# A change to a kernel

A Trainium2 kernel in raw Bass. Each change is traced through the code before it is run; then its result is given, and at the end why.

## The inputs

From the reference program:

~~~python
D_MODEL = 1024
BATCH = 1
SEQ = 256
DEPTH = 1
CTX_LEN = 256
GRID_W = 64
EPS = 1e-6
ATT_HEADS = 8
ATT_KV_HEADS = 2
ATT_GROUP = ATT_HEADS // ATT_KV_HEADS
HEAD_DIM = 128
ROPE_PAIRS_PER_AXIS = HEAD_DIM // 4
ROPE_THETA = 10000.0
Q_BLOCK = 128
GLA_HEADS = 4
GLA_DK = 64
GLA_DV = 128
GLA_RANK = 16
GLA_TAU = 16.0
GLA_CHUNK = 64
HY_WIDTH = 512
HY_ORDER = 2
HY_BANDS = 16
HY_EMB = 1 + 2 * HY_BANDS
HY_FFN = 64
HY_DECAY_SLOW = -math.log(1e-2) / 1.5
HY_DECAY_FAST = -math.log(1e-2) / 0.3
N_EXPERTS = 16
N_GROUPS = 4
EXPERTS_PER_GROUP = N_EXPERTS // N_GROUPS
TOP_K = 2
D_EXPERT = 512
N_BRANCH = 3
ATT_Q_W = ATT_HEADS * HEAD_DIM
ATT_KV_W = ATT_KV_HEADS * HEAD_DIM
GLA_K_W = GLA_HEADS * GLA_DK
GLA_V_W = GLA_HEADS * GLA_DV
KV_SPLITS = (ATT_KV_W, ATT_KV_W, GLA_K_W, GLA_V_W, 2 * GLA_RANK)
REST_SPLITS = (ATT_Q_W, GLA_K_W, GLA_V_W, 3 * HY_WIDTH, N_BRANCH * D_MODEL)
N_KV_COLS = sum(KV_SPLITS)
N_IN = N_KV_COLS + sum(REST_SPLITS)
DEPTH_2 = 2
PLE_DIM = 256
def setup_inputs(seed=0):
    out = dict(first_inputs(seed))
    for name, value in second_inputs(seed + 1).items():
        if name != "x":
            out[name + "_2"] = value
    return out
def setup_inputs(seed=0):
    import zlib
    import numpy as np
    out = dict(_drawn_inputs(seed))
    spreads = {}
    factors = {'q_norm_g': 8.0,
     'k_norm_g': 8.0,
     'gla_ba': 8.0,
     'gla_norm_g': 5.134,
     'hy_conv_b': 4.454,
     'hy_pos_b1': 8.0,
     'hy_sin_freq': 8.0,
     'hy_pos_b2': 5.719,
     'hy_decay': 2.85,
     'ab_q_norm_2': 8.0,
     'ab_kv_norm_2': 8.0,
     'c_subln_2': 8.0,
     'ffn_conv_b_2': 8.0}
    for name, (base, spread) in spreads.items():
        noise = np.random.default_rng([zlib.crc32(name.encode()), seed]).standard_normal(out[name].shape)
        drawn = base * np.exp(spread * noise) if base else spread * noise
        out[name] = jnp.asarray(drawn.astype(out[name].dtype))
    for name, factor in factors.items():
        out[name] = (out[name] * factor).astype(out[name].dtype)
    return out
~~~

## The kernel

This version passes the check below. Parts that the changes do not touch are left out, as marked.

~~~python
from collections import namedtuple
from contextlib import ExitStack
import math
import numpy as np
import concourse.bass as bass
from concourse import mybir
F32 = mybir.dt.float32
I32 = mybir.dt.int32
F32R = mybir.dt.float32r
ALU = mybir.AluOpType
ACT = mybir.ActivationFunctionType
AX = mybir.AxisListType
Piece = namedtuple("Piece", "src k0 nk c0 n raw place")
Held = namedtuple("Held", "hi lo n")
Op = namedtuple("Op", "hi lo ready")
NT = 256
EPS = 1e-6
EPSILONS = [1e-6, 1e-5]
# ... lines 19 to 24 stand in the diff
ARENA = 24320
MAGIC = 12582912.0
TWO_PI = 2 * math.pi
# ... lines 28 to 32 left out
S = (2, 3)
FFN_BLOCKS = [(0, 512), (512, 512), (1024, 512), (1536, 512), (2048, 512), (2560, 256)]
# ... lines 35 to 43 left out
def shape_constants():
# ... lines 45 to 66 left out
    ang = np.concatenate([(tok // 64).astype(f)[:, None] * inv, (tok % 64).astype(f)[:, None] * inv], axis=1)
    ang = np.repeat(ang, 2, axis=1).T.astype(np.float64)
    out |= {"cosx": np.cos(ang), "sinx": np.sin(ang)}
# ... lines 70 to 75 left out
        fq[b:b + 16, 1] = fb
    tn = np.stack([-(i / 256.0), -((i + 128) / 256.0)], axis=1)
# ... lines 78 to 85 stand in the diff
        n += out[k].shape[1]
    consts = np.concatenate([np.asarray(out[k], f) for k in small], axis=1)
# ... lines 88 to 98 left out
    gr = 2 * cos.T / 512
# ... lines 100 to 103 left out
    dft = np.concatenate([fwd, inv_t], axis=1).astype(f)
    q = np.arange(128)[:, None, None] + 128 * np.arange(2)[None, :, None]
    d = np.abs(q - np.arange(256)[None, None, :])
    count = (d <= 64) * 1.0 + (d % 4 == 0) + (d % 16 == 0)
    neg = np.where(count > 0, 0.0, -1e30)
    mask = np.concatenate([count.reshape(128, 512), neg.reshape(128, 512)], axis=1).astype(f)
# ... lines 110 to 113 left out
    return consts, at, dft, mask, np.ascontiguousarray(z.T.astype(f))
CONSTS, CAT, DFT, AMASK, POSEMB = shape_constants()
def wide(ap, n):
    return ap.unsqueeze(1).broadcast_to([ap.shape[0], n, ap.shape[1]])
# ... lines 118 to 130 stand in the diff
    def __init__(self, sem):
# ... lines 132 to 137 stand in the diff
        if not self.final and label not in self.value:
            return self.of(label[0]), 0, 0
        return self.of(label[0]), self.value[label], self.level[label]
    def bank(self, *label):
# ... lines 142 to 149 stand in the diff
        return self.cuts().index(i) % WS if i < len(self.stream) else 0
    def before(self, i):
        n = self.cuts().index(i)
        return self.cuts()[n - WS] if n >= WS else None
class Program:
    def __init__(self, book, eng):
        self.book, self.eng, self.seen = book, eng, {}
        self.pieces, self.ahead = lambda: 0, lambda level: None
    def up(self, *label, by=1):
        b, s = self.book, SHARED.get(label[0], label[0])
        b.count[s] = b.count.get(s, 0) + by
        b.value[label], b.level[label] = b.count[s], self.pieces()
        return b.of(label[0]), by
    def wait_ge(self, sem, value, level=0):
        self.ahead(level)
        if value > self.seen.get(id(sem), 0):
            self.seen[id(sem)] = value
            self.eng.wait_ge(sem, value)
# ... lines 168 to 172 left out
class Memory:
    def __init__(self, nc, ctx, D, out):
        self.D, self.out = D, out
        def sb(name, cols, dt=F32):
            return ctx.enter_context(nc.sbuf_tensor(name, [128, cols], dt))
        self.raw = [sb(f"raw{i}", PIECE) for i in range(RAW)]
        self.cut = [sb(f"cut{i}", 2 * PIECE, F32R) for i in range(WS)]
        self.cst = sb("cst", CONSTS.shape[1])
        self.vec = sb("vec", NV)
        self.XT = sb("XT", 2048)[:, :].rearrange("p (i n) -> p i n", i=2)
# ... lines 183 to 186 left out
        at = nc.sbuf_base
        self.arena = sb("arena", ARENA)
        self.pairs = nc.alloc_sbuf_tensor_at("pairs", [128, ARENA], F32R, offset=at)
        self.bank = [ctx.enter_context(nc.psum_tensor(f"bank{i}", [128, 512], F32)) for i in range(8)]
        self.stat_at = {}
        self.lay_out()
    def f(self, o, n, split=None):
        assert o + n <= ARENA
        ap = self.arena[:, o:o + n]
        return ap if split is None else ap.rearrange("p (a b) -> p a b", a=split)
# ... lines 197 to 203 left out
    def cols(self, name, n):
        if name not in self.stat_at:
            o = sum(k for _, k in self.stat_at.values())
            assert o + n <= 640
            self.stat_at[name] = (o, n)
        o, n = self.stat_at[name]
        return self.stat[:, o:o + n]
    def C(self, name):
        o, n = CAT[name]
        return self.cst[:, o:o + n]
    def vcol(self, name, i=0, n=1):
        return self.vec[:, VOFF[name] + i:VOFF[name] + i + n]
    def lay_out(self):
# ... lines 217 to 220 left out
        self.XC = f(5664, 2048, 2)
        self.HF = f(7712, 5120)
        self.DF = f(12832, 2560)
        self.DFf = self.DF[:, 0:1536].rearrange("p (k n) -> p k n", k=2)
        self.DFi = self.DF[:, 1536:2560].rearrange("p (k n) -> p k n", k=4)
        self.w3 = f(15392, 2048)
        self.dec = f(17440, 4096, 2)
        self.dcy = f(21536, 2048)
        self.hid = f(23584, 256)
# ... lines 230 to 239 stand in the diff
        self.YF = f(21536, 2048, 4)
        self.TP = f(23584, 512)
# ... lines 242 to 289 left out
        self.P = self.pairs[:, 20424:21192].rearrange("p (i n) -> p i n", i=2)
# ... lines 291 to 329 left out
def tensor_program(K, M, pe):
    P = Program(K, pe)
    at, up, C, D, bank = K.at, P.up, M.C, M.D, M.bank
    turn, held, taken, late, ahead = {}, {}, [0], [], [AHEAD]
    P.pieces = lambda: taken[0] + ahead[0]
    def mm(o, l, r, start, stop):
        return pe.matmul(o, l, r, start=start, stop=stop, skip_group_check=True)
# ... lines 337 to 340 left out
    def chain(o, sides):
        for i, (l, r) in enumerate(sides):
            last = mm(o, l, r, i == 0, i == len(sides) - 1)
        return last
    def turned(o, src):
        return pe.transpose(o, src, C("ident")[0:src.shape[0], 0:src.shape[0]])
    def claim(label, free, among=Q):
        turn[among] = turn.get(among, 0) + 1
        b = among[turn[among] % len(among)]
        if b in held:
            P.wait_ge(*at(*held[b]))
        held[b], K.banks[label] = free, b
        return bank[b]
    def take(src, k0, nk, c0, n, raw=False, place=None):
        i = taken[0]
        taken[0] += 1
        if not K.final and i == len(K.stream):
# ... lines 358 to 364 stand in the diff
        return Held(hi, lo, i)
    def leave(h, inst, *label):
        K.used[h.n] = label or ("used", h.n)
        inst.then_inc(*up(*K.used[h.n]))
    def group(name, m0, src, c0, nt, Xs, nk, free, width=128, banks=Q, hook=None):
        units = [(j, X) for j in range(nt) for X in Xs]
        n = nt * width
        per = min(PIECE // n, nk)
# ... lines 373 to 394 left out
    def project(name, src, c0, tiles, Xs, nk, free, width=128, banks=Q, hook=None):
# ... lines 396 to 416 left out
    def mod_columns():
        while late:
            c = late.pop(0)
            P.wait_ge(*K.load("cst"))
# ... lines 421 to 428 left out
    def mod_chunk(c):
        for k0 in (0, 4):
            h = take(D["w_mod"], k0, 4, 512 * c, 512)
            if k0 == 0:
                o = claim(("modrow", c), ("mrow", c), (1,))
            P.wait_ge(*at("sct"))
            for k in range(4):
                for i, x in enumerate((h.hi, h.lo)):
                    last = mm(o[:, :], M.sct[:, 4 * (k0 + k):4 * (k0 + k) + 128], x[:, k, :],
                              k0 + k == 0 and i == 0, k0 + k == 7 and i == 1)
            if k0:
                leave(h, last, "modrow", c)
            else:
                leave(h, last)
        mod_columns()
        if c not in (4, 5, 10, 11):
            late.append(c)
    def turn_block(key, src, among=Q, parts=1, name=None):
        outs = [claim(("tr", key, j), ("lo", name, j) if name else ("mo", key, j), among) for j in range(4)]
        for i in range(2) if parts == 1 else (0,):
            for j in range(4):
# ... lines 450 to 454 left out
                if i == 1 or parts == 2:
                    last.then_inc(*up("tr", key, j))
    def rows(key, w, X, nk, r0, tile, ready, first, last_, free, among, order, place=None, label=None):
# ... lines 458 to 473 left out
        if last_:
            pieces = [(take(w, r0 + k0, 2, 0, 1024, place=place), k0) for k0 in range(tail, nk, 2)]
            ahead[0] = 1
            for i, q in order:
# ... lines 478 to 483 left out
                else:
                    last.then_inc(*up("rw", key, i, q))
            ahead[0] = AHEAD
    def spread_row(c, among):
        o = claim(("gr", c), ("G", c), among)
        P.wait_ge(*K.load("brow", 1 + c // 8))
        P.wait_ge(*at("mrow", c))
        x = 512 * (c % 2)
        mm(o[:, :], C("fold")[0:5, 0:1].broadcast_to([5, 128]), M.mrow[0:5, x:x + 512], True, True).then_inc(*up("gr", c))
    def norm_sums(key, rq, m, among=S):
        o = claim(("nss", key), ("nn", key), among)
        P.wait_ge(*at("nsq", key))
        for i in range(m):
            last = mm(o[:, i:i + 1], rq[:, 128 * i:128 * i + 128], C("ones")[:, 0:1], True, True)
        last.then_inc(*up("nss", key))
    def norm_spread(key, rr, n):
        P.wait_ge(*at("nro", key))
        P.wait_ge(*at("nrr", key))
        mm(bank[K.bank("nss", key)][:, 0:n], C("ones"), rr, True, True).then_inc(*up("nbc", key))
    def rotate(key, ready, R, src, parts, among=S):
        o = claim(("rot", key), ("rs", key), among)
# ... lines 505 to 511 stand in the diff
    mm(o[0:64, 0:256], M.w1[0:33, :], M.pemb[0:33, :], True, True).then_inc(*up("ang", 0))
    o = claim(("ang", 1), ("anga", 1), (5,))
# ... lines 514 to 538 stand in the diff
    HL, HR = M.HL, M.HR
    for c in (2, 0, 1):
        project(("u", c), W, 3104 + 512 * c, 4, (HL,), 8, lambda m: ("uv", 4 * c + m + 1))
    def spectrum(o_):
        for i in range(2):
            o = claim(("zt", o_, i), ("ZT", o_, i))
            P.wait_ge(*(at("z", 0, 3) if o_ else at("uv", 11)))
            for c in range(4):
                last = turned(o[:, c * 128:c * 128 + 128], M.UV[:, 8 + c, i * 128:i * 128 + 128])
            last.then_inc(*up("zt", o_, i))
        for j, c0 in enumerate((0, 128, 512, 384)):
            o = claim(("xf", o_, j), ("XF", o_, j))
            P.wait_ge(*at("ZT", o_, 1))
# ... lines 552 to 557 stand in the diff
                         [(M.YF[:, j, c * 128:c * 128 + 128], M.DFi[:, j, :]) for j in range(4)])
        last.then_inc(*up("yb", o_, c0))
    spectrum(0)
    mod_chunk(6)
    convolved(0, 0)
    convolved(0, 2)
    mod_chunk(7)
    spectrum(1)
    mod_chunk(8)
    convolved(1, 0)
# ... lines 568 to 573 stand in the diff
    for h in range(2):
        norm_sums(("ak", h), M.RQa[h], 4)
    for h in range(2):
        norm_spread(("ak", h), M.RRa[h], 512)
    for h in range(2):
        rotate(("ak", h), ("nn", ("ak", h)), C("Rax"), M.RNa[h][:, 0:256], 128)
# ... lines 580 to 593 left out
    def scores(u):
# ... lines 595 to 599 left out
        mm(o[:, :], M.QTa[:, h, i * 128:i * 128 + 128], M.KTa[:, h // 4, :], True, True).then_inc(*up("s", "a", u))
# ... lines 601 to 606 left out
    def weighed(u):
# ... lines 608 to 611 left out
        c0 = (h // 4) * 128
# ... lines 613 to 624 left out
    for i in range(4):
        o = claim(("la", i), ("LAm", i))
        P.wait_ge(*at("GA", 0))
        P.wait_ge(*K.load("w2z", 2))
        chain(o[:, :], [(M.GA[96:128, i * 128:i * 128 + 128], M.W2[96:128, :]),
                        (C("ones")[96:97, :], M.W2B[96:97, :])]).then_inc(*up("la", i))
# ... lines 631 to 819 left out
    def hidden(e, hook=lambda: None):
        for x, bs in ((0, (4, 6)), (1, (5, 7))):
            for k0 in (0, 4):
                h = take(D[EX[x]][e::4], k0, 4, 0, 512, place=3)
                for half, b in enumerate(bs):
                    if k0 == 0:
                        claim(("hd", e, b), ("hdg" if b % 2 == 0 else "hdu", e, b), (b,))
                    o = bank[b]
                    for j in range(2):
                        c = slice((2 * half + j) * 128, (2 * half + j) * 128 + 128)
                        for k in range(4):
                            P.wait_ge(*at(*H2S.ready(k0 + k)))
                            last = mm3(o[:, j * 256:j * 256 + 256], (h.hi[:, k, c], h.lo[:, k, c]),
                                       (H2S.hi[:, k0 + k, :], H2S.lo[:, k0 + k, :]), k0 + k == 0 and j == 0, k0 + k == 7)
                    if k0 and half == 0:
                        last.then_inc(*up("hd", e, b))
                if k0:
                    leave(h, last, "hd", e, b)
                else:
                    leave(h, last)
            if x == 0:
                hook()
# ... lines 842 to 889 left out
        ahead[0] = 1
# ... lines 891 to 898 left out
        ahead[0] = AHEAD
    def ffn(i, X):
        wg, wu, wd = (D[n][i] for n in ("ffn_w_gate", "ffn_w_up", "ffn_w_down"))
        def hid(c):
            c0, n = FFN_BLOCKS[c]
# ... lines 904 to 967 left out
        last = mm3(o[0:96, 0:256], (h.hi[:, k, 160:256], h.lo[:, k, 160:256]), (X.hi[:, k, :], X.lo[:, k, :]), k == 0, k == 7)
    leave(h, last, "kr")
    def plain_sums(name, nk):
        o = claim(("ps", name), ("rmsq", name), Q)
        P.wait_ge(*at("sq", name, 0))
        chain(o[:, 0:NT], [(C("ones"), M.CSQ[:, k, :]) for k in range(nk)]).then_inc(*up("ps", name))
# ... lines 974 to 1020 left out
    order = [("cq", 0, 0), ("cq", 4, 512), ("ck", 0, 1024), ("ck", 4, 1536)]
    for n, (name, m0, c0) in enumerate(order):
        hooks = [lambda: None, lambda: None]
        if n:
            before, b0, _ = order[n - 1]
# ... lines 1026 to 1056 left out
def vector_program(K, M, v):
    P = Program(K, v)
    at, up, C, D, w = K.at, P.up, M.C, M.D, P.wait_ge
    n_cut = [0]
    def cut_until(level):
        while n_cut[0] < min(level, len(K.stream)):
            i = n_cut[0]
            n_cut[0] += 1
            p = K.stream[i]
# ... lines 1066 to 1072 stand in the diff
        w(*at("hi", name, j))
        v.tensor_tensor(lo, src, hi.bitcast(F32), ALU.subtract).then_inc(*up("lo", name, j))
    def invert(key, x):
        w(*at("rmsq", key))
        v.reciprocal(x, x).then_inc(*up("rms", key))
# ... lines 1078 to 1092 left out
    a64 = M.ang[0:64, :]
    for layer in range(2):
        b = 2 * layer
        w(*K.load("h64"))
        w(*at("ang", layer))
        v.tensor_scalar(a64, M.bank[K.bank("ang", layer)][0:64, 0:256], M.h64[0:64, b:b + 1], M.h64[0:64, 1:2],
                        ALU.add, ALU.mult).then_inc(*up("anga", layer))
# ... lines 1100 to 1107 stand in the diff
            w(*at("f", i, q))
            src = M.bank[K.bank("f", i, q)][:, :]
            if i == 0 and q % 2 == 1:
                v.scalar_tensor_tensor(out=dst, in0=src, scalar=C("row0"), in1=dd, op0=ALU.mult,
# ... lines 1112 to 1143 stand in the diff
                    long(M.vcol("b_mod", 0, 16), 2), ALU.add).then_inc(*up("mod", 0))
    def factors(key, scale, scl, gname):
        v.scalar_tensor_tensor(out=scl, in0=scale, scalar=1.0, in1=M.vcol(gname, 0, 8), op0=ALU.add,
                               op1=ALU.mult).then_inc(*up("scl", key))
    def second_parts(name, F, dst):
        for j in range(4):
            cut_lo(name, j, dst.lo[:, 2 * j:2 * j + 2, :], F[:, 2 * j:2 * j + 2, :], dst.hi[:, 2 * j:2 * j + 2, :])
# ... lines 1151 to 1154 left out
    def conv(m, src, dst, wname, w0, w1, *label):
# ... lines 1156 to 1158 left out
        v.scalar_tensor_tensor(out=dst[:, 0:255], in0=src[:, 1:256], scalar=M.vcol(wname, w1), in1=dst[:, 0:255],
                               op0=ALU.mult, op1=ALU.add).then_inc(*up(*label))
    for c in (2, 0, 1):
        for m0 in (0, 2):
            src = M.bank[K.bank("pj", ("u", c), m0)]
            w(*at("uva", 4 * c + m0 + 1))
# ... lines 1165 to 1176 stand in the diff
            v.tensor_tensor(M.YF[:, j, :], R, a, ALU.mult).then_inc(*up("v"))
            v.tensor_tensor(M.TP, I, bb, ALU.mult).then_inc(*up("v"))
# ... lines 1179 to 1186 left out
    def gated(o, dst):
        z = M.UV[:, 8:12, :]
        for c0 in (0, 2):
# ... lines 1190 to 1204 stand in the diff
        w(*at("v"))
        m = rt.shape[1]
        v.tensor_tensor(rr.rearrange("p (m t) -> p m t", m=m), wide(C("ident"), m), long(rt, 128),
# ... lines 1208 to 1214 left out
    def turn_cos(src, dst, cos, n):
        v.tensor_tensor(dst, src.rearrange("p (n t) -> p n t", n=n), wide(cos, n), ALU.mult).then_inc(*up("v"))
    def turn_sin(key, dst, sin, RC, n, lo, hi):
        w(*at("rot", key))
        c3 = RC[lo:hi, 0:n * 256].rearrange("p (n t) -> p n t", n=n)
        src = M.bank[K.bank("rot", key)][lo:hi, 0:n * 256]
        v.tensor_tensor(c3, src.rearrange("p (n t) -> p n t", n=n), wide(sin, n), ALU.mult).then_inc(*up("rs", key))
# ... lines 1222 to 1228 left out
    def divided(name, u, E, g):
        l = M.cols((name, u, "l"), g)
        n = 512 // g
        v.reciprocal(l, l).then_inc(*up("v"))
# ... lines 1233 to 1268 left out
    for i in range(4):
        w(*at("KEe", i))
        w(*at("GKK", 2))
        v.tensor_tensor(M.KE[:, i, :, :], M.KE[:, i, :, :], wide(M.GKK[:, i, :], 2), ALU.mult).then_inc(*up("KE", i))
# ... lines 1273 to 1284 left out
    for d in range(2):
        c0 = 0 if d == 0 else 3
# ... lines 1287 to 1326 left out
        src = M.bank[K.bank("pj", "hy", m)][:, :].rearrange("p (j t) -> p j t", j=2)
# ... lines 1328 to 1353 left out
            v.tensor_tensor(y, M.bank[K.bank("rw", "wo", i, q)][:, :], M.G1[:, x], ALU.mult).then_inc(*up("wor", i, q))
# ... lines 1355 to 1392 left out
    def largest():
        rank = C("rank")[:, 0:4]
# ... lines 1395 to 1418 left out
    def places():
# ... lines 1420 to 1489 left out
        src = M.bank[2 + u % 2][:, :].rearrange("p (j t) -> p j t", j=4)
# ... lines 1491 to 1513 left out
        v.tensor_scalar(sinn, M.POS, C("freq")[:, n:n + 1], None, ALU.mult).then_inc(*up("v"))
# ... lines 1515 to 1567 left out
    def turned(name, n_groups, dst, cos, sin, RN, RC, lo=0, hi=128, first=0):
# ... lines 1569 to 1639 left out
    def layer_norm(i, which, key_in, dst):
# ... lines 1641 to 1644 left out
        def sums(b, q):
            x = M.XT[:, b, 512 * q:512 * q + 512]
            w(*at("rw", key_in, b, q))
            v.scalar_tensor_tensor(out=x, in0=x, scalar=ALPHA, in1=M.bank[K.bank("rw", key_in, b, q)][:, :],
                                   op0=ALU.mult, op1=ALU.add).then_inc(*up("z", key, b, q))
# ... lines 1650 to 1692 left out
    def activate_ffn(i, c):
        c0, n = FFN_BLOCKS[c]
# ... lines 1695 to 1715 left out
    def ple(i):
        for q in range(2):
            for b in range(2):
# ... lines 1719 to 1721 left out
                v.tensor_tensor(g, g, M.bank[K.bank("rw", ("pp", i), b, q)][:, :], ALU.mult).then_inc(*up("pgm", i, b, q))
# ... lines 1723 to 1733 left out
    def differ(u):
# ... lines 1735 to 1738 left out
        v.reciprocal(l2, l2).then_inc(*up("v"))
        v.reciprocal(l, l).then_inc(*up("v2"))
# ... lines 1741 to 1768 left out
def scalar_program(K, M, a):
    P = Program(K, a)
    at, up, C, D, w = K.at, P.up, M.C, M.D, P.wait_ge
    n_cut = [0]
    def cut_until(level):
        while n_cut[0] < min(level, len(K.stream)):
            i = n_cut[0]
            n_cut[0] += 1
            p = K.stream[i]
            if not p.raw:
                n = p.nk * p.n
# ... lines 1780 to 1786 stand in the diff
    def root(key, sums, d, eps, dst):
        a.activation(dst, sums, ACT.Sqrt, scale=1.0 / d,
                     bias=C("eps")[:, EPSILONS.index(eps):EPSILONS.index(eps) + 1]).then_inc(*up("rmsq", key))
    a.dma_start(M.cc, D["cc"]).then_inc(*up("ld_cc", by=16))
    a.dma_start(M.w1[0:33, :], D["hy_pos_w1"]).then_inc(*up("ld_w1", by=16))
# ... lines 1792 to 1801 stand in the diff
        w(*at("modrow", c))
# ... lines 1803 to 1830 stand in the diff
        a.activation(junk, X[:, i, :], ACT.Square, accum_out=ss[:, i:i + 1]).then_inc(*up("ssq", key, i))
        w(*at("ssq", key, i))
# ... lines 1833 to 1846 stand in the diff
        for j in range(4):
            w(*at("tr", key, j))
            for t in range(2):
                k = 2 * j + t
                a.activation(F[:, k, :], M.bank[K.bank("tr", key, j)][:, t * 256:t * 256 + 256], ACT.Identity,
# ... lines 1852 to 1861 stand in the diff
            for j in range(2):
# ... lines 1863 to 1868 stand in the diff
            a.activation(M.ZT[:, i, :], M.bank[K.bank("zt", o, i)][:, :], ACT.Copy).then_inc(*up("ZT", o, i))
        if o:
# ... lines 1871 to 1873 left out
        for j in range(4):
            w(*at("xf", o, j))
            a.activation(M.XF[:, j, :], M.bank[K.bank("xf", o, j)][:, :], ACT.Copy).then_inc(*up("XF", o, j))
# ... lines 1877 to 1884 left out
    def norm_copy(name, m, x, rq, *free):
        key = (name, m)
        a.activation(x, M.bank[free[0]][:, 0:512], ACT.Copy).then_inc(*up("rn", name, m))
        w(*at("rn", name, m))
        a.activation(rq, x, ACT.Square).then_inc(*up("nsq", key))
    def norm_root(key, rt, eps):
        w(*at("nss", key))
        m = rt.shape[1]
        a.activation(rt, M.bank[K.bank("nss", key)][:, 0:m], ACT.Sqrt, scale=1.0 / 128,
                     bias=C("eps")[:, EPSILONS.index(eps):EPSILONS.index(eps) + 1]).then_inc(*up("nro", key))
# ... lines 1895 to 1901 left out
    for i in (0, 2):
        w(*at("pj", "av", i))
        a.activation(M.VVa[:, i:i + 2, :], M.bank[K.bank("pj", "av", i)][:, :].rearrange("p (i n) -> p i n", i=2),
                     ACT.Copy).then_inc(*up("VVa", i))
# ... lines 1906 to 1917 left out
    def weights(name, u, src, E, g, scale, full=True):
# ... lines 1919 to 1929 left out
    def flipped(name, u, PT):
# ... lines 1931 to 1933 left out
        a.activation(PT[u % 2], M.bank[K.bank("pt", name, u)][:, :], ACT.Copy).then_inc(*up("PT", name, u))
    for i in range(16 + 3):
# ... lines 1936 to 1941 left out
        if i >= 3:
            u = i - 3
            w(*at("y", "a", u))
            a.activation(M.YATT[:, u // 2, (u % 2) * 128:(u % 2) * 128 + 128], M.bank[K.bank("y", "a", u)][:, 0:128],
                         ACT.Copy).then_inc(*up("YA", "a", u))
    for m in range(2):
        w(*at("pj", "gk", m))
        a.activation(M.GKT[:, m, :], M.bank[K.bank("pj", "gk", m)][:, :], ACT.Copy).then_inc(*up("GKT", m))
    w(*at("pj", "ga", 0))
    a.activation(M.GA[96:128, :], M.bank[K.bank("pj", "ga", 0)][96:128, :], ACT.Copy).then_inc(*up("GA", 0))
    for i in range(4):
        w(*at("pj", "gv", i))
        a.activation(M.GV[:, i, :], M.bank[K.bank("pj", "gv", i)][:, :], ACT.Copy).then_inc(*up("GV", i))
    for i in range(4):
# ... lines 1956 to 1959 left out
        a.activation(lw, M.bank[K.bank("la", i)][:, :], ACT.Abs).then_inc(*up("LAe", i))
# ... lines 1961 to 1972 left out
        src = M.bank[K.bank("cum", d)][:, :].rearrange("p (j t) -> p j t", j=2)
# ... lines 1974 to 2100 left out
    def copied(name, m, dst, before=None, rows=128):
# ... lines 2102 to 2137 left out
    for key, x, nk, d, dst in (("lq", M.CQ, 3, 384, ("CQS", M.CQS)), ("lk", M.CK, 2, 256, ("CKS", M.CKS))):
# ... lines 2139 to 2157 left out
    for i in range(2):
        w(*at("vl", i))
        a.activation(M.VV[:, i, 0:512], M.bank[K.bank("vl", i)][:, :], ACT.Copy).then_inc(*up("VV", "l", i))
# ... lines 2161 to 2174 left out
    def layer_norm(i, which, dst):
        key = ("ln", i, which)
        MV, rs = M.cols("bn_aggr", 4), M.cols(("rs", "ln"), 2)
        def root(b):
            w(*at("var", key, b))
            a.activation(rs[:, b:b + 1], MV[:, 2 * b + 1:2 * b + 2], ACT.Sqrt,
                         bias=C("eps")[:, 1:2]).then_inc(*up("std", key, b))
        def first(b, j):
            w(*at("tr", key, b, j))
            src = M.bank[K.bank("tr", key, b, j)][:, :].rearrange("p (j t) -> p j t", j=4)
            a.activation(M.XS.hi[:, 4 * j:4 * j + 4, 128 * b:128 * b + 128], src, ACT.Copy).then_inc(*up("hi", dst, b, j))
# ... lines 2186 to 2191 left out
    def activate_ffn(i, c):
        c0, n = FFN_BLOCKS[c]
        tiles = [c0 // 128 + 2 * q for q in range(n // 256)]
        for m in tiles:
# ... lines 2196 to 2200 left out
            for j in range(2):
                a.activation(M.A0[:, par, j * 256:j * 256 + 256], M.bank[bg][:, j * 256:j * 256 + 256], ACT.Identity,
                             scale=M.vcol("ffn_conv_w_2", 66 * i + 22 + m + j),
                             bias=M.vcol("ffn_conv_b_2", 22 * i + m + j)).then_inc(*up("fc", i, m + j))
# ... lines 2205 to 2226 left out
    order = [("cq", 0), ("cq", 2), ("cq", 4), ("cq", 6), ("ck", 0), ("ck", 2), ("ck", 4), ("ck", 6)]
# ... lines 2228 to 2248 left out
            cut_hi("XSm1", j, M.XS.hi[:, 2 * j:2 * j + 2, :], M.MX[:, 2 * j:2 * j + 2, :])
    after_mixer(1)
# ... lines 2251 to 2273 stand in the diff
            x = slice(512 * q, 512 * q + 512)
            sp.dma_start(M.out[:, b, x], M.XT[:, b, x]).then_inc(*up("out", by=16))
    w(K.sem("out"), 64)
def gpsimd_program(K, M, g):
    P = Program(K, g)
    at, up, D, w = K.at, P.up, M.D, P.wait_ge
    g.dma_start(M.mrow[4:5, :], D["b_rows"][0:1, :]).then_inc(*up("ld_brow", 0, by=16))
    w(*at("YA", "a", 15))
    g.dma_start(M.W2[96:128, :], D["w2z"][0:32, :]).then_inc(*up("ld_w2z", 0, by=16))
    g.dma_start(M.W2B[96:97, :], D["w2z"][32:33, :]).then_inc(*up("ld_w2z", 1, by=16))
    w(*at("YGLA", 1))
    g.dma_start(M.RWT, D["router_w"].rearrange("(k p) e -> p k e", p=128)).then_inc(*up("ld_rw", 0, by=16))
    g.dma_start(M.RB, D["router_b"].partition_broadcast(128)).then_inc(*up("ld_rw", 1, by=16))
    g.dma_start(M.IOTA, D["iota"].partition_broadcast(128)).then_inc(*up("ld_rw", 2, by=16))
    w(*at("gr", 5))
    g.dma_start(M.mrow[4:5, :], D["b_rows"][1:2, :]).then_inc(*up("ld_brow", 1, by=16))
    w(*at("scat"))
    g.dma_start(M.PT0, D["pT"]).then_inc(*up("ld_pp", by=16))
    g.dma_start(M.POSI.bitcast(I32), D["positions"].partition_broadcast(128)).then_inc(*up("ld_pos", by=16))
    g.dma_start(M.AM, D["amask"]).then_inc(*up("ld_am", by=16))
    g.dma_start(M.LP.rearrange("p a b -> p (a b)"), D["c_lambda"].partition_broadcast(128)).then_inc(*up("ld_lp", by=16))
    for n, (i, which) in enumerate(((0, 0), (0, 1), (1, 0), (1, 1))):
        if n:
            j, before = divmod(n - 1, 2)
# ... lines 2298 to 2302 left out
        g.dma_start(M.LNR, D["ln_rows"][n].partition_broadcast(128)).then_inc(*up("ld_lnr", by=16))
def build(nc, D, out):
    with ExitStack() as ctx:
        known = {}
        def sem(name):
            if name not in known:
                known[name] = ctx.enter_context(nc.semaphore("s_" + name))
            return known[name]
        M = Memory(nc, ctx, D, out)
        K = Book(sem)
        programs = (tensor_program, vector_program, scalar_program, gpsimd_program)
        for _ in range(3):
# ... lines 2315 to 2317 left out
        K.count, K.final = {}, True
        with nc.Block() as block:
            @block.tensor
            def _(e):
                tensor_program(K, M, e)
            @block.vector
            def _(e):
                vector_program(K, M, e)
            @block.scalar
            def _(e):
                scalar_program(K, M, e)
            @block.gpsimd
            def _(e):
                gpsimd_program(K, M, e)
            @block.sync
            def _(e):
                sync_program(K, M, e)
def arrays(x):
# ... lines 2336 to 2339 left out
    d |= {"consts": CONSTS, "dft": DFT, "amask": AMASK, "posemb": POSEMB, "iota": np.arange(128, dtype=np.float32)}
# ... lines 2341 to 2374 left out
~~~

## The check

Each version is built for the chip and then run in the instruction-level simulator with its race detector on. The run must end, and the outputs must be finite and agree with the reference within bounds. A version can fail by a data race, a semaphore race, a deadlock, NaN or inf, wrong values, a read of memory that it has not written, or a refusal by the build. The simulator fills memory that was never written with NaN and refuses most reads of bytes that still belong to an earlier tile.

## Change 1, to the kernel above

~~~diff
--- before.py
+++ after.py
@@ -19,6 +19,7 @@
 ALPHA = 4 ** 0.25
 LAMBDA_INIT = 0.8 - 0.6 * math.exp(-0.3)
 RAW = 5
+RAW_FIRST = 3
 WS = 3
 AHEAD = 2
 PIECE = 2048
@@ -78,8 +79,8 @@
     out |= {"freq": fq, "negt": tn, "row0": (i > 0)[:, None] * 1.0,
             "rank": np.tile(16.0 - np.arange(16), (128, 1)),
             "fold": (s % 2 == i[None, :2]) * 1.0, "eps": np.tile([EPSILONS], (128, 1))}
-    small = ["ident", "ones", "Tf", "Tb", "SGf", "SGb", "SFf", "SFb", "Rax", "Ra", "Rb", "cosx", "sinx",
-             "freq", "negt", "row0", "rank", "fold", "eps"]
+    small = ["ident", "ones", "freq", "negt", "row0", "rank", "fold", "eps", "Tf", "Tb", "SGf", "SGb", "SFf", "SFb",
+             "Rax", "Ra", "Rb", "cosx", "sinx"]
     at, n = {}, 0
     for k in small:
         at[k] = (n, out[k].shape[1])
@@ -118,13 +119,13 @@
 def long(ap, n):
     return ap.unsqueeze(2).broadcast_to([ap.shape[0], ap.shape[1], n])
 SHARED = {}
-for _s, _names in {"sums": ("ps", "tr", "rw", "gr"), "filter_pe": ("ang", "f", "hs", "hf"),
+for _s, _names in {"sums": ("ps", "tr", "rw", "gr"), "filter_pe": ("ang", "f", "hsm", "hf"),
                    "gla_pe": ("la", "cum", "ke", "kk", "ss", "gs", "go"), "gate_pe": ("rt", "gt", "gb", "tt", "cnt", "gx", "sg", "ptp", "scat"),
                    "down": ("dn", "fd0", "fd1"), "filter_dve": ("anga", "angc", "F", "PM", "hsum", "HF"),
                    "gla_dve": ("LAm", "LA", "KE", "KI", "SS", "AT", "YGLA"), "norm_dve": ("z", "var", "xn", "x1", "wor", "dnr", "pgm"),
                    "gate_dve": ("GH", "cntv", "idx", "P", "G4", "gates", "GD", "SGT", "GT", "XGl"),
                    "norm_act": ("ssq", "std", "mo", "G", "pga"), "gate_act": ("S3", "XGh", "PTs", "GB", "fg"), "expert_pe": ("hs", "ht", "ds", "ys"),
-                   "filter_act": ("dec", "AB", "hid"),
+                   "filter_act": ("dec", "AB", "hid", "HFa"),
                    "gla_act": ("GKT", "GA", "GV", "LAe", "LAl", "GKK", "GQ", "EN", "KEe", "OG")}.items():
     SHARED.update({_n: _s for _n in _names})
 class Book:
@@ -132,6 +133,7 @@
         self.sem = sem
         self.value, self.level, self.banks, self.used = {}, {}, {}, {}
         self.stream, self.count, self.final = [], {}, False
+        self.places, self.placed_of = [], 0
     def of(self, family):
         return self.sem(SHARED.get(family, family))
     def at(self, *label):
@@ -142,8 +144,21 @@
         return self.banks.get(label, 0)
     def load(self, name, n=1):
         return self.sem("ld_" + name), 16 * n
+    def place(self, i):
+        if len(self.places) <= i or self.placed_of != len(self.stream):
+            wide = next((j for j, p in enumerate(self.stream) if p.place is not None), len(self.stream))
+            order = list(range(RAW_FIRST, RAW)) + [(wide + j) % RAW_FIRST for j in range(RAW_FIRST)]
+            self.places, count, last = [], [0] * RAW, [None] * RAW
+            for j in range(max(i + 1, len(self.stream))):
+                s = j % RAW_FIRST if j < wide else order[(j - wide) % RAW]
+                count[s] += 1
+                self.places.append((s, count[s], last[s]))
+                last[s] = j
+            self.placed_of = len(self.stream)
+        return self.places[i]
     def landed(self, i):
-        return self.sem(f"raw{i % RAW}"), 16 * (i // RAW + 1)
+        s, n, _ = self.place(i)
+        return self.sem(f"raw{s}"), 16 * n
     def cuts(self):
         return [i for i, p in enumerate(self.stream) if not p.raw]
     def slot(self, i):
@@ -230,10 +245,10 @@
         self.w1, self.w2, self.h64, self.pemb = f(0, 64), f(64, 64), f(128, 3), f(256, 256)
         self.ang, self.kk = f(512, 256), f(768, 256)
         self.F = f(1024, 4096, 2)
-        self.PM = f(17440, 4096).rearrange("p (s i o n) -> p s i o n", s=2, i=2, o=2)
-        self.AB = self.w3.rearrange("p (i d n) -> p i d n", i=2, d=2)
-        self.rec = [self.dcy[:, 0:512], self.dcy[:, 512:1024]]
-        self.XN, self.FX = f(15392, 2048, 2), f(17440, 2048, 8)
+        self.HFs = [self.HF[:, 512 * i:512 * i + 512] for i in range(10)]
+        self.PM = [f(o, 2048).rearrange("p (s i n) -> p s i n", s=2, i=2) for o in (5664, 17440)]
+        self.AB = [self.raw[RAW_FIRST + o][:, :].rearrange("p (i d n) -> p i d n", i=2, d=2) for o in range(2)]
+        self.XN, self.FX = f(15392, 2048, 2), self.raw[RAW_FIRST][:, :].rearrange("p (i n) -> p i n", i=8)
         self.UV = f(17440, 3072, 12)
         self.ZT = f(20512, 1024, 2)
         self.XF = f(15392, 2048, 4)
@@ -358,7 +373,7 @@
             K.stream.append(Piece(src, k0, nk, c0, n, raw, place))
         if raw:
             P.wait_ge(*K.landed(i))
-            return Held(M.raw[i % RAW][:, 0:nk * n].rearrange("p (k n) -> p k n", k=nk), None, i)
+            return Held(M.raw[K.place(i)[0]][:, 0:nk * n].rearrange("p (k n) -> p k n", k=nk), None, i)
         P.wait_ge(*at("lo_w", i))
         both = M.cut[K.slot(i)]
         hi, lo = (both[:, o:o + nk * n].rearrange("p (k n) -> p k n", k=nk) for o in (0, PIECE))
@@ -505,7 +520,7 @@
         P.wait_ge(*at(*ready))
         n = src.shape[1]
         mm(o[0:parts, 0:n], R, src, True, True).then_inc(*up("rot", key))
-    mod_chunk(0)
+    ahead[0] = 0
     o = claim(("ang", 0), ("anga", 0), (4,))
     P.wait_ge(*K.load("w1"))
     P.wait_ge(*K.load("pemb"))
@@ -514,25 +529,36 @@
     P.wait_ge(*K.load("w2"))
     P.wait_ge(*at("hid", 0))
     mm(o[0:64, 0:256], M.w2[0:64, :], M.hid[0:64, :], True, True).then_inc(*up("ang", 1))
-    for i in range(2):
-        for q in range(4):
-            o = claim(("f", i, q), ("F", i, q))
-            P.wait_ge(*K.load("w3"))
-            P.wait_ge(*at("hid", 1))
-            mm(o[:, :], M.hid[0:64, i * 128:i * 128 + 128], M.w3[0:64, q * 512:q * 512 + 512], True,
-               True).then_inc(*up("f", i, q))
+    for o_ in range(2):
+        for i in range(2):
+            for q in (2 * o_, 2 * o_ + 1):
+                o = claim(("f", i, q), ("F", i, q))
+                P.wait_ge(*K.load("w3"))
+                P.wait_ge(*at("hid", 1))
+                mm(o[:, :], M.hid[0:64, i * 128:i * 128 + 128], M.w3[0:64, q * 512:q * 512 + 512], True,
+                   True).then_inc(*up("f", i, q))
+    def filter_spectrum(o_):
+        for j, (c0, s) in enumerate(((0, 0), (128, 0), (256, 1), (384, 1), (640, 0))):
+            o = claim(("hf", o_, j), ("HFa" if j < 2 else "HF", o_, j), (2, 3, 4, 5, 6, 7))
+            P.wait_ge(*K.load("dft"))
+            P.wait_ge(*at("PM", o_))
+            chain(o[:, :], [(M.DFf[:, i, c0:c0 + 128], M.PM[o_][:, s, i, :]) for i in range(2)]).then_inc(*up("hf", o_, j))
+    def filter_sums(o_):
+        o = claim(("hsm", o_), ("hsum", o_), (2, 3, 4, 5, 6, 7))
+        P.wait_ge(*at("AB", o_))
+        for c in range(4):
+            last = chain(o[:, c:c + 1], [(M.AB[o_][:, i, d, 128 * c:128 * c + 128], C("ones")[:, 0:1])
+                                         for i in range(2) for d in range(2)])
+        last.then_inc(*up("hsm", o_))
+    filter_spectrum(0)
+    filter_sums(0)
+    mod_chunk(0)
+    filter_spectrum(1)
+    filter_sums(1)
     mod_chunk(1)
     mod_chunk(2)
-    for o_ in range(2):
-        o = claim(("hs", o_), ("hsum", o_), S)
-        P.wait_ge(*at("AB", o_))
-        chain(o[:, :], [(C("ones"), M.AB[:, i, d, :]) for i in range(2) for d in range(2)]).then_inc(*up("hs", o_))
-        for j, (c0, s) in enumerate(((0, 0), (128, 0), (256, 1), (384, 1), (640, 0))):
-            o = claim(("hf", o_, j), ("HF", o_, j))
-            P.wait_ge(*K.load("dft"))
-            P.wait_ge(*at("PM", o_))
-            chain(o[:, :], [(M.DFf[:, i, c0:c0 + 128], M.PM[:, s, i, o_, :]) for i in range(2)]).then_inc(*up("hf", o_, j))
     turn_block("x", M.XN)
+    ahead[0] = AHEAD
     mod_chunk(3)
     mod_columns()
     W = D["w_in"]
@@ -552,6 +578,7 @@
             chain(o[:, :], [(M.DFf[:, i, c0:c0 + 128], M.ZT[:, i, :]) for i in range(2)]).then_inc(*up("xf", o_, j))
     def convolved(o_, c0):
         o = claim(("yb", o_, c0), ("z", o_, c0 + 1))
+        P.wait_ge(*K.load("dfti"))
         P.wait_ge(*at("YF", o_, 1))
         for c in (c0, c0 + 1):
             last = chain(o[:, (c - c0) * 256:(c - c0) * 256 + 256],
@@ -568,6 +595,7 @@
     convolved(1, 2)
     turn_block("c", M.XC)
     mod_chunk(9)
+    P.wait_ge(*K.load("cst2"))
     tokens = [tokens_of(X, i) for X in (HL, HR) for i in range(2)]
     project("ak", W, 0, 2, (HL, HR), 8, lambda m: ("rn", "ak", m))
     token_major("av", W, 256, 256, tokens, 8, lambda i: ("VVa", i))
@@ -1066,7 +1094,7 @@
             if not p.raw:
                 n, both = p.nk * p.n, M.cut[K.slot(i)]
                 w(*at("hi_w", i)[:2])
-                v.tensor_tensor(both[:, PIECE:PIECE + n], M.raw[i % RAW][:, 0:n], both[:, 0:n].bitcast(F32),
+                v.tensor_tensor(both[:, PIECE:PIECE + n], M.raw[K.place(i)[0]][:, 0:n], both[:, 0:n].bitcast(F32),
                                 ALU.subtract).then_inc(*up("lo_w", i))
     P.ahead, P.pieces = cut_until, lambda: n_cut[0]
     def cut_lo(name, j, lo, src, hi):
@@ -1100,8 +1128,9 @@
         w(*at("anga", layer))
         reduce_angle(a64, a64, M.kk[0:64, :])
         v.tensor_scalar(a64, a64, PI_F, -PI_F, ALU.min, ALU.max).then_inc(*up("angc", layer))
-    for i in range(2):
-        for q in range(4):
+    cut_until(1)
+    def taps(i, q):
+        if True:
             dst, dd = M.F[:, i, q * 512:q * 512 + 512], M.dec[:, i, q * 512:q * 512 + 512]
             w(*K.load("cst"))
             w(*at("dec", i))
@@ -1112,32 +1141,44 @@
                                        op1=ALU.mult).then_inc(*up("F", i, q))
             else:
                 v.tensor_tensor(dst, src, dd, ALU.mult).then_inc(*up("F", i, q))
-    w(*at("F", 1, 3))
     for o in range(2):
+        for i in range(2):
+            for q in (2 * o, 2 * o + 1):
+                taps(i, q)
+        w(*at("F", 1, 2 * o + 1))
         for i in range(2):
             for s, op in ((0, ALU.add), (1, ALU.subtract)):
                 x, y = (M.F[:, i, (2 * o + d) * 512:(2 * o + d) * 512 + 512] for d in range(2))
-                v.tensor_tensor(M.PM[:, s, i, o, :], x, y, op).then_inc(*(up("PM", o) if (i, s) == (1, 1) else up("v")))
-    for o in range(2):
-        w(*at("hs", o))
-        v.tensor_scalar(M.rec[o], M.bank[K.bank("hs", o)][:, :], EPS, None, ALU.add).then_inc(*up("hsum", o))
-        w(*at("hsum", o))
-        v.reciprocal(M.rec[o], M.rec[o]).then_inc(*up("v"))
-        w(*at("v"))
-        for j in range(5):
-            w(*at("hf", o, j))
-            v.tensor_tensor(M.HF[:, 512 * (5 * o + j):512 * (5 * o + j) + 512], M.bank[K.bank("hf", o, j)][:, :],
-                            M.rec[o], ALU.mult).then_inc(*up("HF", o, j))
+                v.tensor_tensor(M.PM[o][:, s, i, :], x, y, op).then_inc(*(up("PM", o) if (i, s) == (1, 1) else up("v")))
     def over_root(key, X, XN, i):
         rs = M.cols(("rs", key), 2)[:, i:i + 1]
         w(*at("std", key, i))
         v.reciprocal(rs, rs).then_inc(*up("v"))
         w(*at("v"))
         v.tensor_scalar(XN[:, i, :], X[:, i, :], rs, None, ALU.mult).then_inc(*up("xn", key, i))
+    def filter_out(o):
+        for j in (2, 3, 4):
+            w(*at("hf", o, j))
+            v.tensor_copy(M.HFs[5 * o + j], M.bank[K.bank("hf", o, j)][:, :]).then_inc(*up("HF", o, j))
+    TAPS, SKIP = M.cols("taps", 8), M.cols("skip", 8)
+    def filter_sums(o):
+        c = slice(4 * o, 4 * o + 4)
+        w(*K.load("vec"))
+        w(*at("hsm", o))
+        v.tensor_scalar(TAPS[:, c], M.bank[K.bank("hsm", o)][:, 0:4], EPS, None, ALU.add).then_inc(*up("hsum", o))
+        w(*at("hsum", o))
+        v.tensor_tensor(SKIP[:, c], TAPS[:, c], M.vcol("hy_skip", 4 * o, 4), ALU.mult).then_inc(*up("v"))
+        w(*at("v"))
+        v.reciprocal(TAPS[:, c], TAPS[:, c]).then_inc(*up("v"))
+    cut_until(3)
+    filter_out(0)
+    filter_sums(0)
     for i in range(2):
         over_root("x", M.XT, M.XN, i)
-    for i in range(2):
-        over_root("c", M.XC, M.XC, i)
+    cut_until(5)
+    filter_out(1)
+    filter_sums(1)
+    cut_until(8)
     w(*K.load("vec"))
     w(*at("modcol", 3))
     v.tensor_tensor(M.mod[:, 0:16, :], M.bank[0][:, 0:32].rearrange("p (m c) -> p m c", c=2),
@@ -1165,12 +1206,15 @@
             for j in range(2):
                 m = 4 * c + m0 + j
                 conv(m, src[:, j * 256:j * 256 + 256], M.UV[:, m, :], "hy_conv_w", m, 24 + m, "uv", m)
+    for i in range(2):
+        over_root("c", M.XC, M.XC, i)
     def products(o):
         for j in range(2):
             R, I = M.XF[:, j, :], M.XF[:, 2 + j, :]
             hf = lambda k: M.HF[:, 512 * (5 * o + k):512 * (5 * o + k) + 512]
             a, bb = hf(j), hf(2 + j)
             d = hf(4) if j == 0 else a
+            w(*at("HFa", o, 1))
             w(*at("XF", o, 3))
             if o:
                 w(*at("yb", 0, 2))
@@ -1190,15 +1234,17 @@
             w(*at("yb", o, c0))
             for c in (c0, c0 + 1):
                 src = M.bank[K.bank("yb", o, c0)][:, (c - c0) * 256:(c - c0) * 256 + 256]
-                v.scalar_tensor_tensor(out=z[:, c, :], in0=z[:, c, :], scalar=M.vcol("hy_skip", 4 * o + c), in1=src,
+                v.scalar_tensor_tensor(out=z[:, c, :], in0=z[:, c, :], scalar=SKIP[:, 4 * o + c:4 * o + c + 1], in1=src,
                                        op0=ALU.mult, op1=ALU.add).then_inc(*up("v"))
                 w(*at("v"))
-                v.tensor_tensor(dst[:, c, :], z[:, c, :], M.UV[:, 4 * o + c, :], ALU.mult).then_inc(*up("z", o, c))
+                v.scalar_tensor_tensor(out=dst[:, c, :], in0=z[:, c, :], scalar=TAPS[:, 4 * o + c:4 * o + c + 1],
+                                       in1=M.UV[:, 4 * o + c, :], op0=ALU.mult, op1=ALU.mult).then_inc(*up("z", o, c))
     products(0)
     gated(0, M.UV[:, 8:12, :])
     products(1)
     gated(1, M.YHY)
     second_parts("HR", M.T1a, M.HR)
+    w(*K.load("cst2"))
     def norm_spread(key, rt, rr):
         w(*at("nro", key))
         v.reciprocal(rt, rt).then_inc(*up("v"))
@@ -1780,7 +1826,7 @@
                 w(*K.landed(i))
                 if K.before(i) is not None:
                     w(*at(*K.used.get(K.before(i), ("used", -1)))[:2])
-                a.activation(M.cut[K.slot(i)][:, 0:n], M.raw[i % RAW][:, 0:n], ACT.Copy).then_inc(*up("hi_w", i))
+                a.activation(M.cut[K.slot(i)][:, 0:n], M.raw[K.place(i)[0]][:, 0:n], ACT.Copy).then_inc(*up("hi_w", i))
     P.ahead, P.pieces = cut_until, lambda: n_cut[0]
     def cut_hi(name, j, hi, src):
         a.activation(hi, src, ACT.Copy).then_inc(*up("hi", name, j))
@@ -1792,10 +1838,10 @@
     a.dma_start(M.pemb[0:33, :], D["posemb"]).then_inc(*up("ld_pemb", by=16))
     a.dma_start(M.h64[0:64, :], D["hy64"]).then_inc(*up("ld_h64", by=16))
     a.dma_start(M.w2[0:64, :], D["hy_pos_w2"]).then_inc(*up("ld_w2", by=16))
+    a.dma_start(M.w3[0:64, :], D["hy_pos_w3"]).then_inc(*up("ld_w3", by=16))
+    a.dma_start(M.DF[:, 0:1536], D["dft"][:, 0:1536]).then_inc(*up("ld_dft", by=16))
+    a.dma_start(M.XT, D["xT"]).then_inc(*up("ld_xT", by=16))
     a.dma_start(M.vec[:, :], D["vecs"]).then_inc(*up("ld_vec", by=16))
-    a.dma_start(M.DF, D["dft"]).then_inc(*up("ld_dft", by=16))
-    a.dma_start(M.XT, D["xT"]).then_inc(*up("ld_xT", by=16))
-    a.dma_start(M.XC, D["ctxT"]).then_inc(*up("ld_ctxT", by=16))
     w(*K.load("cc"))
     a.activation(M.sc.rearrange("p k c -> p (k c)"), M.cc, ACT.Silu).then_inc(*up("sc"))
     def mod_row(c, *before):
@@ -1803,28 +1849,33 @@
         if before:
             w(*at(*(before if len(before) > 1 else ("modcol", before[0]))))
         a.activation(M.mrow[0:4, 512 * (c % 2):512 * (c % 2) + 512], M.bank[1][0:4, :], ACT.Copy).then_inc(*up("mrow", c))
-    mod_row(0)
-    for layer in range(2):
+    def hidden(layer):
         w(*at("angc", layer))
         if layer:
             w(*at("ang", 1))
         a.activation(M.hid[0:64, :], M.ang[0:64, :], ACT.Sin).then_inc(*up("hid", layer))
+    hidden(0)
     w(*K.load("dcy"))
-    a.activation(M.dcy, M.dcy, ACT.Abs).then_inc(*up("a"))
-    w(*at("a"))
+    a.activation(M.dcy, M.dcy, ACT.Abs).then_inc(*up("dcy"))
+    cut_until(1)
+    hidden(1)
+    w(*at("dcy"))
     w(*K.load("cst"))
     for i in range(2):
         a.activation(M.dec[:, i, :], M.dcy, ACT.Exp, scale=C("negt")[:, i:i + 1]).then_inc(*up("dec", i))
+    cut_until(3)
     def absolute(o):
+        w(*at("F", 1, 2 * o + 1))
         for i in range(2):
             for d in range(2):
                 src = M.F[:, i, (2 * o + d) * 512:(2 * o + d) * 512 + 512]
-                a.activation(M.AB[:, i, d, :], src, ACT.Abs).then_inc(*(up("AB", o) if (i, d) == (1, 1) else up("a")))
-    w(*at("F", 1, 3))
+                a.activation(M.AB[o][:, i, d, :], src, ACT.Abs).then_inc(*(up("AB", o) if (i, d) == (1, 1) else up("a")))
+    def filter_out(o):
+        for j in range(2):
+            w(*at("hf", o, j))
+            a.activation(M.HFs[5 * o + j], M.bank[K.bank("hf", o, j)][:, :], ACT.Copy).then_inc(*up("HFa", o, j))
     absolute(0)
-    mod_row(1)
-    mod_row(2, 0)
-    w(*at("hs", 0))
+    filter_out(0)
     absolute(1)
     def roots_of(key, X, i, junk):
         ss, rs = M.cols(("ss", key), 2), M.cols(("rs", key), 2)
@@ -1833,14 +1884,18 @@
         a.activation(rs[:, i:i + 1], ss[:, i:i + 1], ACT.Sqrt, scale=1.0 / 1024,
                      bias=C("eps")[:, 0:1]).then_inc(*up("std", key, i))
     w(*K.load("xT"))
-    w(*at("AB", 1))
-    w(*at("hs", 1))
+    w(*at("f", 1, 3))
     for i in range(2):
         roots_of("x", M.XT, i, M.XN[:, i, :])
-    w(*K.load("ctxT"))
-    w(*at("PM", 1))
-    for i in range(2):
-        roots_of("c", M.XC, i, M.F[:, i, 0:1024])
+    cut_until(4)
+    mod_row(0)
+    cut_until(5)
+    filter_out(1)
+    cut_until(6)
+    mod_row(1)
+    cut_until(7)
+    mod_row(2, 0)
+    cut_until(8)
     mod_row(3, 1)
     def modulated(key, F, scl, shift, dst, name):
         w(*at("scl", key))
@@ -1852,10 +1907,11 @@
                              scale=scl[:, k:k + 1], bias=shift[:, k:k + 1]).then_inc(*(up("mo", key, j) if t else up("a")))
             w(*at("mo", key, j))
             cut_hi(name, j, dst.hi[:, 2 * j:2 * j + 2, :], F[:, 2 * j:2 * j + 2, :])
-    w(*at("hf", 1, 4))
+    w(*at("hsm", 1))
     modulated("x", M.FX, M.cols("scl0", 8), M.mod[:, 0:8, 0], M.HL, "HL")
     w(*K.load("vec"))
     w(*at("hf", 1, 4))
+    w(*at("PM", 1))
     for c in (2, 0, 1):
         for m0 in (0, 2):
             w(*at("pj", ("u", c), m0))
@@ -1863,6 +1919,9 @@
                 m = 4 * c + m0 + j
                 a.activation(M.UV[:, m, :], M.bank[K.bank("pj", ("u", c), m0)][:, j * 256:j * 256 + 256], ACT.Identity,
                              scale=M.vcol("hy_conv_w", 12 + m), bias=M.vcol("hy_conv_b", m)).then_inc(*up("uva", m))
+    w(*K.load("ctxT"))
+    for i in range(2):
+        roots_of("c", M.XC, i, M.raw[4][:, 1024 * i:1024 * i + 1024])
     def spectrum(o):
         for i in range(2):
             w(*at("zt", o, i))
@@ -2251,23 +2310,29 @@
 def sync_program(K, M, sp):
     P = Program(K, sp)
     at, up, D, w = K.at, P.up, M.D, P.wait_ge
-    sp.dma_start(M.cst[:, :], D["consts"]).then_inc(*up("ld_cst", by=16))
+    early = CAT["Tf"][0]
+    sp.dma_start(M.cst[:, 0:early], D["consts"][:, 0:early]).then_inc(*up("ld_cst", by=16))
     sp.dma_start(M.dcy, D["hy_decay"].partition_broadcast(128)).then_inc(*up("ld_dcy", by=16))
-    sp.dma_start(M.w3[0:64, :], D["hy_pos_w3"]).then_inc(*up("ld_w3", by=16))
     groups = None
     for i, p in enumerate(K.stream):
         if p.place is not None and groups is None:
             w(*at("idx"))
             groups = [sp.value_load(M.IDX[0:1, s:s + 1], min_val=0, max_val=3) for s in range(4)]
-        if i >= RAW:
-            w(*(at(*K.used[i - RAW]) if K.stream[i - RAW].raw else at("lo_w", i - RAW)))
+        if i == 8:
+            sp.dma_start(M.DF[:, 1536:2560], D["dft"][:, 1536:2560]).then_inc(*up("ld_dfti", by=16))
+            w(*at("hf", 0, 4))
+            sp.dma_start(M.XC, D["ctxT"]).then_inc(*up("ld_ctxT", by=16))
+            sp.dma_start(M.cst[:, early:], D["consts"][:, early:]).then_inc(*up("ld_cst2", by=16))
+        s, _, before = K.place(i)
+        if before is not None:
+            w(*(at(*K.used[before]) if K.stream[before].raw else at("lo_w", before)))
         rows, columns = slice(p.k0 * 128, (p.k0 + p.nk) * 128), slice(p.c0, p.c0 + p.n)
         if p.place is None:
             src = p.src[rows, columns].rearrange("(k p) n -> p k n", p=128)
         else:
             src = p.src[bass.ds(groups[p.place], 1), rows, columns].rearrange("g (k p) n -> p (g k) n", p=128)
-        sp.dma_start(M.raw[i % RAW][:, 0:p.nk * p.n].rearrange("p (k n) -> p k n", k=p.nk),
-                     src).then_inc(*up(f"raw{i % RAW}", by=16))
+        sp.dma_start(M.raw[s][:, 0:p.nk * p.n].rearrange("p (k n) -> p k n", k=p.nk),
+                     src).then_inc(*up(f"raw{s}", by=16))
     for q in range(2):
         for b in range(2):
             w(*at("xn", "out", b, q))
~~~

### Trace

1. Hunks, in order:
 - `RAW_FIRST = 3`.
 - The `small` columns are reordered, with Tf onward last.
 - SHARED: `hs` becomes `hsm` in filter_pe; `HFa` joins filter_act.
 - Book gains `place`, used by `landed` and every raw index.
 - Layout: PM is now 5664 and 17440 (2048 each), AB is raw[3] and raw[4], FX is raw[3], HFs are views of HF, and rec is gone.
 - PE: filter sums become a column [128,4], ang, f and order 0's filter matmuls move ahead of mod_chunk(0), banks are 2..7, `ahead[0]` is 0 until the x turn, and `dfti` and `cst2` waits are added.
 - DVE: taps split by o, `filter_out`, TAPS and SKIP, explicit `cut_until`, and root c moved later.
 - ACT: load order, `dcy` label, HFa copies, root c junk in raw[4].
 - SP: split consts and dft, XC load at i == 8, raw slots from `place`.

2. Piece slots. Before the first placed piece, at index `wide`, slot j%3 is used. Pieces 0,1,2 take slots 0,1,2 at 16; piece 3 takes slot 0 at 32 and waits for lo_w 0. From `wide` the order is 3, 4, wide%3, (wide+1)%3, (wide+2)%3. Piece wide+2 thus follows piece wide-3, the oldest of the three. Pieces `wide` and `wide+1` have `before` None. Is raw[3] then overwritten unordered? SP first executes `w(*at("idx"))`, a value many stages after the x modulation and root c's junk that used raw[3] and raw[4]. Closed by that wait.

3. Do three raw buffers starve the cuts? ACT's cut i already needs used[i-3], because WS is 3, and used[i-3] needs lo_w(i-3). For cut pieces the DMA wait adds nothing. Raw pieces taken before `wide` are not visible in the printed lines, so that part stays unconfirmed.

4. AB and FX sharing. AB[0] is raw[3], read by `hsm` 0; FX is written in `modulated("x")` after `w(*at("hsm", 1))`, later on the same PE semaphore. The junk for root c writes raw[4] (AB[1]) after that same wait. Each junk half is 1024 columns of 2048. Closed.

5. PM overlaps. PM[0] at 5664..7712 is XC's space. SP waits `at("hf", 0, 4)`, the fifth and last reader of PM[0], before loading XC. PM[1] at 17440..19488 is dec[:,0,:]. DVE writes it after `w(*at("F", 1, 3))`, when every tap has read dec. UV at 17440..20512 is written by ACT after hf(1,4) and PM 1. XN at 15392 overlays w3; ACT waits `at("f", 1, 3)`, the last w3 read. All close.

6. Consts. Columns before Tf are ident, ones, freq, negt, row0, rank, fold and eps. Printed early uses are ident, ones, negt, row0, fold and eps, all in the first load. Rax first appears on PE after `cst2`; DVE waits `cst2` after the HR second parts, before its cos and sin work. The forward dft is columns 0..1535, exactly DFf, and `convolved` waits `dfti`. Closed for the printed uses.

7. Deadlock, first trips. PE: ang 0, ang 1, eight f, spectrum and sums 0, chunk 0 (pieces 0,1), spectrum and sums 1, chunks 1 and 2 (2..5), turn x, chunk 3 (6,7).
 - DVE finishes angc 0 and 1, then lo_w 0 needs hi_w 0. ACT issues that before hidden(1), needing only landed(0).
 - DVE cuts to 3 before `filter_out(0)`. ACT's cuts 1 and 2 precede `absolute(0)` and need no PE use. hsm 0 gets AB 0.
 - Chunk 0 has lo_w 0 and 1. ACT's cut 3 waits used[0]: chunk 0 supplies it without needing that cut.
 - DVE's `cut_until(5)` needs hi_w 3 and 4. ACT does 3, mrow 0, then 4 after used[1], before its `filter_out(1)`. Spectrum 1's and sums 1's banks wait on HFa 0, HF 0 and hsum 0, all issued earlier.

8. Middle and last trips. Chunk 1 needs lo_w 3, already cut. ACT's cut 5 waits used[2], chunk 1's first half. Mod row 1 and cut 6 follow used[3]. Chunk 2 needs lo_w 5; DVE's `cut_until(8)` takes hi_w 5 as it arrives. Mod row 2 waits modcol 0, issued at the end of chunk 1 from mrow 0. Cut 7 waits used[4]. Chunk 3 takes 6 and 7. Its modrow label has level 8+2 = 10, so ACT cuts 8 and 9 first: they need used[5] and used[6], both available, and SP's i == 8 block waits only hf(0,4). No cycle found.

9. Does moving root c stall DVE? ACT runs it straight after the uva loop; DVE reaches `over_root("c")` after the convs, whose uva inputs precede it on ACT. SP's ctxT load is independent. Closed.

10. PSUM. `claim` tracks `held` per bank, whatever the tuple. Five hf and one hsm take six banks. In hsm, four column groups run one after another; each start clears bits, not finished data, as the Trainium skill's PSUM page states, so earlier columns stand. The only reads, DVE on hsm and DVE or ACT on hf, carry the held labels.

11. Arithmetic. hsm column c has out[m] = sum over positions of AB[.,128c+m], so partition is channel, as in UV. Formerly yb*r + skip*z, times u, with r = 1/(sum+eps). Now (skip*(sum+eps)*z + yb)*r*u: the same. SKIP is formed before TAPS is inverted, with a `v` wait between. The Vector page warns that a [P,1] scalar just written can be stale; `gated` waits `v` before TAPS, and many `v` waits pass before SKIP is read.

12. HF producers. `products` waits `HFa` for j 0 and 1. For j 2..4 DVE's own copies precede `w(*at("hsum", 1))`, a later count on filter_dve. Each shared semaphore still has one incrementing engine: HFa is ACT, HF and hsum DVE, hsm PE.

13. Legality. fp32 [128,128] stationary and [128,1] moving operands, out in one bank; ACT and DVE read PSUM. `cols` grows by 16 of 640; the other users are partly left out, so the total cannot be formed.

14. Forecast: a pass. The riskiest access is the unguarded first DMA into raw[3], closed by `w(*at("idx"))`; the next is XC over PM[0], closed by `w(*at("hf", 0, 4))`. Remaining doubt is raw pieces and arena names in left-out lines.

Verdict before the run: it passes the check (chance of passing: 77 in 100).

### Result

The version passed the check.

## Why change 1 passed

A near version failed with a data race:

~~~text
RaceCondition: Single-core race (core 0)
READ(arena) without proper synchronization with prior op WRITE(arena) which is DVE instruction #25, but this READ is only synchronized with DVE instructions through #22.
Prior Instruction I-10246 : DVE TensorTensor out=[dt.float32@arena_set+18464:[[24320, 128], [1, 512]]] in=[dt.float32@arena_set+3072:[[24320, 128], [1, 512]], dt.float32@arena_set+3584:[[24320, 128], [1, 512]]] op=AluOpType.add  update:S[s_v]++1
[cut]
~~~

From that version to this one:

~~~diff
--- before.py
+++ after.py
@@ -247,5 +247,5 @@
         self.F = f(1024, 4096, 2)
         self.HFs = [self.HF[:, 512 * i:512 * i + 512] for i in range(10)]
-        self.PM = f(17440, 4096).rearrange("p (s i o n) -> p s i o n", s=2, i=2, o=2)
+        self.PM = [f(o, 2048).rearrange("p (s i n) -> p s i n", s=2, i=2) for o in (5664, 17440)]
         self.AB = [self.raw[RAW_FIRST + o][:, :].rearrange("p (i d n) -> p i d n", i=2, d=2) for o in range(2)]
         self.XN, self.FX = f(15392, 2048, 2), self.raw[RAW_FIRST][:, :].rearrange("p (i n) -> p i n", i=8)
@@ -543,5 +543,5 @@
             P.wait_ge(*K.load("dft"))
             P.wait_ge(*at("PM", o_))
-            chain(o[:, :], [(M.DFf[:, i, c0:c0 + 128], M.PM[:, s, i, o_, :]) for i in range(2)]).then_inc(*up("hf", o_, j))
+            chain(o[:, :], [(M.DFf[:, i, c0:c0 + 128], M.PM[o_][:, s, i, :]) for i in range(2)]).then_inc(*up("hf", o_, j))
     def filter_sums(o_):
         o = claim(("hsm", o_), ("hsum", o_), (2, 3, 4, 5, 6, 7))
@@ -1150,5 +1150,5 @@
             for s, op in ((0, ALU.add), (1, ALU.subtract)):
                 x, y = (M.F[:, i, (2 * o + d) * 512:(2 * o + d) * 512 + 512] for d in range(2))
-                v.tensor_tensor(M.PM[:, s, i, o, :], x, y, op).then_inc(*(up("PM", o) if (i, s) == (1, 1) else up("v")))
+                v.tensor_tensor(M.PM[o][:, s, i, :], x, y, op).then_inc(*(up("PM", o) if (i, s) == (1, 1) else up("v")))
     def over_root(key, X, XN, i):
         rs = M.cols(("rs", key), 2)[:, i:i + 1]
@@ -2321,4 +2321,5 @@
         if i == 8:
             sp.dma_start(M.DF[:, 1536:2560], D["dft"][:, 1536:2560]).then_inc(*up("ld_dfti", by=16))
+            w(*at("hf", 0, 4))
             sp.dma_start(M.XC, D["ctxT"]).then_inc(*up("ld_ctxT", by=16))
             sp.dma_start(M.cst[:, early:], D["consts"][:, early:]).then_inc(*up("ld_cst2", by=16))
~~~

The easiest place to break was the sum and difference buffer lying over the decay table. `self.dec = f(17440, 4096, 2)` is read by `taps`, which now runs per order: order 1's taps come after order 0's sums.

In the near version PM was one block, `f(17440, 4096)`, indexed `[:, s, i, o, :]`. Element s=0, i=1, o=0 starts at 17440 + 1024 = 18464, the output column in the message. Its inputs, 3072 and 3584, are `F` row 1, q 0 and 1. Columns 18464 to 18975 are also `dec[:, 0, 1024:1536]`, which `taps(0, 2)` reads next. The reader is cut from the message, but #25 is the third of order 0's four sums, so the first is #23; synchronised through #22 is what `taps(0, 2)` has from `w(*at("F", 1, 2 * o + 1))`, the wait before those sums. Only synchronisation is reported, but by the code the overlap would also put sums where decay was expected (not run).

The passing layout line `for o in (5664, 17440)` moves order 0 off `dec`. Order 1 still covers `dec[:, 0, :]`, but is written after all eight taps and `w(*at("F", 1, 2 * o + 1))`. The new place is XC's, so SP has `w(*at("hf", 0, 4))` before the `ctxT` load: the last matmul reading order 0's PM. The message reports a read with no wait on the earlier write; that the DRAIN after each Vector op does not make a same-engine read after a write safe is stated by the Trainium skill's page VectorE: DVE Perf Modes. By the code, a wait alone would still have left sums in place of decay; moving order 0's buffer off `dec` removes the overlap too.

The trace in hindsight. The forecast was right. Step 5 decided it: PM[0] in XC's space behind hf(0,4), and PM[1] written after every tap has read `dec`. The last step ranked the first DMA into raw[3] as riskiest and XC over PM[0] next; the near run instead shows the danger at PM over `dec`, which step 5 had closed without naming the alternative layout. The pass settles, for the simulator, the doubts on raw pieces before `wide` (step 3), the `cols` total (step 13) and left-out arena names and constant uses (steps 6 and 14), all of which rested on unprinted lines. It settles nothing about the chip.

To carry over. When a loop is split so that a later pass still reads a table, check each buffer that the earlier pass writes against that table's columns, and make the next writer of the space the buffer is moved into wait for the buffer's last reader.
